# A change to a kernel

A Trainium2 kernel in raw Bass. Each change is traced through the code before it is run; then its result is given, and at the end why.

## The inputs

From the reference program:

~~~python
D_MODEL = 1024
BATCH = 1
SEQ = 256
DEPTH = 2
A_QK_DIM = 64
A_V_DIM = 2 * A_QK_DIM
A_WIDTH = D_MODEL // 2
A_HEADS = A_WIDTH // A_V_DIM
Q_BLOCK = 128
ROPE_THETA = 10000.0
POOL_WINDOWS = (2, 4, 8, 16)
B_WIDTH = D_MODEL // 2
POOL_GROUP = B_WIDTH // len(POOL_WINDOWS)
AB_IN = 3 * A_WIDTH + B_WIDTH
C_DIM = 128
C_HEADS = D_MODEL // C_DIM
C_IN = 4 * D_MODEL
CHUNK = 64
D_FF = ((8 * D_MODEL // 3 + 255) // 256) * 256
ALPHA = (2 * DEPTH) ** 0.25
BETA = (8 * DEPTH) ** -0.25
LN_EPS = 1e-5
N_AB = (DEPTH + 1) // 2
N_C = DEPTH // 2
kernel_name = "diffattn_pool_hgrn2_macaron_deepnorm"
_drawn_inputs = setup_inputs
def setup_inputs(seed: int = 0) -> dict:
    key = jax.random.key(seed)
    ks = jax.random.split(key, 20)
    def n(k, shape, s):
        return jax.random.normal(k, shape, jnp.float32) * s
    x = n(ks[0], (BATCH, SEQ, D_MODEL), 1.0)
    offsets = jax.random.randint(ks[1], (BATCH, 1), 0, 4096, dtype=jnp.int32)
    positions = offsets + jnp.arange(SEQ, dtype=jnp.int32)[None, :]
    return {
        "x": x,
        "positions": positions,
        "ln_gain": 1.0 + n(ks[2], (DEPTH, 3, D_MODEL), 0.05),
        "ln_bias": n(ks[3], (DEPTH, 3, D_MODEL), 0.02),
        "ffn1_w_in": n(ks[4], (DEPTH, D_MODEL, 2 * D_FF), D_MODEL ** -0.5),
        "ffn1_w_out": n(ks[5], (DEPTH, D_FF, D_MODEL), BETA * D_FF ** -0.5),
        "ffn2_w_in": n(ks[6], (DEPTH, D_MODEL, 2 * D_FF), D_MODEL ** -0.5),
        "ffn2_w_out": n(ks[7], (DEPTH, D_FF, D_MODEL), BETA * D_FF ** -0.5),
        "ab_w_in": n(ks[8], (N_AB, D_MODEL, AB_IN), D_MODEL ** -0.5),
        "ab_w_o": n(ks[9], (N_AB, A_WIDTH + B_WIDTH, D_MODEL), BETA * (A_WIDTH + B_WIDTH) ** -0.5),
        "diff_lambda": n(ks[10], (N_AB, 4, A_QK_DIM), 0.1),
        "diff_subln": 1.0 + n(ks[11], (N_AB, A_V_DIM), 0.05),
        "pool_w": n(ks[12], (N_AB, len(POOL_WINDOWS), POOL_GROUP, POOL_GROUP), POOL_GROUP ** -0.5),
        "pool_scale": 1.0 + n(ks[13], (N_AB, B_WIDTH), 0.1),
        "c_w_in": n(ks[14], (N_C, D_MODEL, C_IN), D_MODEL ** -0.5),
        "c_w_o": n(ks[15], (N_C, D_MODEL, D_MODEL), BETA * D_MODEL ** -0.5),
        "c_norm": 1.0 + n(ks[16], (N_C, C_DIM), 0.05),
        "hgrn_gamma": n(ks[17], (DEPTH, D_MODEL), 0.1),
    }
def setup_inputs(seed=0):
    import zlib
    import numpy as np
    out = dict(_drawn_inputs(seed))
    spreads = {}
    factors = {'diff_subln': 5.021, 'pool_scale': 2.676, 'c_norm': 5.266, 'hgrn_gamma': 8.0}
    for name, (base, spread) in spreads.items():
        noise = np.random.default_rng([zlib.crc32(name.encode()), seed]).standard_normal(out[name].shape)
        drawn = base * np.exp(spread * noise) if base else spread * noise
        out[name] = __import__('jax').numpy.asarray(drawn.astype(out[name].dtype))
    for name, factor in factors.items():
        out[name] = (out[name] * factor).astype(out[name].dtype)
    return out
~~~

## The kernel

This version passes the check below. Parts that the changes do not touch are left out, as marked.

~~~python
from contextlib import ExitStack
import concourse.bass as bass
from concourse import mybir
ALU = mybir.AluOpType
ACT = mybir.ActivationFunctionType
AX = mybir.AxisListType
F32 = mybir.dt.float32
F32R = mybir.dt.float32r
I32 = mybir.dt.int32
U8 = mybir.dt.uint8
P = 128
D = 1024
SEQ = 256
TT = SEQ // P
KB = D // P
D_FF = 2816
FC = 256
NC = D_FF // FC
# ... lines 19 to 25 left out
UNIT = 2048
RAW = 3
RING = 6
# ... lines 29 to 34 left out
DEPTH = 2
ALPHA = (2 * DEPTH) ** 0.25
LN_EPS = 1e-5
LAMBDA_INIT = 0.2
# ... lines 39 to 48 left out
C_END = C_MASK + NL * P // 4
ORDER = ("F0", "AB", "F1", "F2", "C", "F3")
def build(nc, x, positions, ln_gain, ln_bias, ffn1_w_in, ffn1_w_out, ffn2_w_in, ffn2_w_out, ab_w_in, ab_w_o,
          diff_lambda, diff_subln, pool_w, pool_scale, c_w_in, c_w_o, c_norm, hgrn_gamma, consts, out):
    with ExitStack() as ctx:
        def sb(name, shape, dt=F32):
            return ctx.enter_context(nc.sbuf_tensor(name, shape, dt))
        def sem(name):
            return ctx.enter_context(nc.semaphore(name))
        raw = sb("raw", [P, RAW, UNIT])
        w_hi = sb("w_hi", [P, RING, UNIT], F32R)
        w_lo = sb("w_lo", [P, RING, UNIT], F32R)
        x_tok = sb("x_tok", [P, TT, D])
        xT_both = sb("xT", [P, KB, 2, SEQ], F32R)
        xT_hi, xT_lo = xT_both[:, :, 0], xT_both[:, :, 1]
        hT_hi = sb("hT_hi", [P, 2, 512], F32R)
        hT_lo = sb("hT_lo", [P, 2, 512], F32R)
        ffn_tok = sb("ffn_tok", [P, 2, TT, FC])
        ln_gb = sb("ln_gb", [P, 2, D])
        arena = sb("arena", [P, 8704])
        decay = sb("decay", [P, TT, 2, N_DECAY, P // 2], F32R)
        ident = sb("ident", [P, P])
        causal = sb("causal", [P, P])
        stats = sb("stats", [P, TT, 2, 6])
        mv = sb("mv", [P, TT, 2])
        veps = sb("veps", [P, TT])
        rstd = sb("rstd", [P, TT])
        mhalf = sb("mhalf", [P, 8])
        cols = sb("cols", [P, 8])
        lam = sb("lam", [P, 8])
        sm_max = sb("sm_max", [P, TT, 2, 2])
        sm_sum = sb("sm_sum", [P, TT, 2, HEADS_A])
        sm_fac = sb("sm_fac", [P, TT, 4])
        eps_sum = sb("eps_sum", [P, TT, HEADS_A])
        pos_f = sb("pos_f", [P, TT])
        ssq = sb("ssq", [P, 2, 8])
        kq_own = sb("kq_own", [P, 2, TT, 2])
        pos_i = sb("pos_i", [P, TT], I32)
        psum = ctx.enter_context(nc.psum_tensor("psum", [P, 8, 512], F32))
        bank = [psum[:, i] for i in (0, 1, 4, 5, 2, 3, 6, 7)]
        pair = [psum[:, 2 * i:2 * i + 2] for i in (0, 2, 1, 3)]
        Y = [bank[0:2], bank[2:4]]
        G = bank[4:6]
        T = bank[6:8]
        PROD = [bank[5], bank[3], bank[2], bank[1], bank[0], bank[6], bank[7]]
        hT_hi_flat, hT_lo_flat = (a[:].rearrange("p a f -> p (a f)") for a in (hT_hi, hT_lo))
        PLAIN, SUMS = RING - 2, RING - 1
# ... lines 96 to 104 left out
        silu_ready, hid_ready, hidT_done, hidT_hi, hidT_lo = (
# ... lines 106 to 113 left out
        y_done, var_ready, rstd_ready, x_ready = sem("y_done"), sem("var_ready"), sem("rstd_ready"), sem("x_ready")
        xT_done, xT_hi_ready, xT_lo_ready = sem("xT_done"), sem("xT_hi_ready"), sem("xT_lo_ready")
        dve_step, act_step, pool_step = sem("dve_step"), sem("act_step"), sem("pool_step")
        out_stored = sem("out_stored")
        S = {n: sem(n) for n in (
            "ab_tables_landed", "pool_tables_landed", "angles_ready", "sincos_ready", "lambda_products", "lambda_exps",
            "rope_done", "u_ready", "v_ready", "qkT_done", "qkT_ready",
            "scores_done", "maxima_ready", "probs_ready", "weights_ready", "weightsT_done", "weightsT_ready", "o_done",
            "eps_ready", "o_squares", "o_rms", "o_ready", "oT_done", "oT_hi", "oT_lo",
            "dT_done", "dT_ready", "poolT_done", "poolT_hi", "poolT_lo",
# ... lines 124 to 130 left out
        AB_CHUNKS = (0, 1, 2, 3)
# ... lines 132 to 134 left out
        C_COLUMN = {"v": 4, "gate": 6}
        KQT_BEFORE_CROSS = (1, 2, 4, 5, 6, 6, 7, 8)
        phases, at = {}, 0
# ... lines 138 to 146 left out
        NORMS = {"F0": (0, 0.5 / ALPHA), "AB": (1, 1.0 / ALPHA), "F1": (2, 0.5 / ALPHA),
                 "F2": (3, 0.5 / ALPHA), "C": (4, 1.0 / ALPHA), "F3": (5, 0.5 / ALPHA)}
        SILUS = {"F0": 0, "F1": 1, "F2": 2, "F3": 3}
# ... lines 150 to 155 left out
        MIX_SLOTS = {"AB": (2, 3, 0, 1, 4, 5) * 2, "C": (2, 3, 0, 1, 4, 5) * 2 + (2, 3, 0, 1, 2, 3, 4, 5)}
        FIRST_PAIR = {"F0": 0, "F1": 1, "F2": 0, "F3": 0}
        slot_of, nth, free_by = [], [], []
# ... lines 159 to 161 left out
        for m, name in enumerate(ORDER):
# ... lines 163 to 165 left out
            for u, kind in enumerate(kinds):
# ... lines 167 to 176 left out
                if name not in FFN:
                    slot = MIX_SLOTS[name][u]
                elif kind in "AB":
                    slot = 2 * ((pairs + FIRST_PAIR[name]) % 2) + (kind == "B")
                    pairs += kind == "B"
                else:
                    slot = PLAIN if kind == "O" else SUMS
# ... lines 184 to 212 left out
        def columns(parts):
            w = D // parts
            return [slice(i * w, (i + 1) * w) for i in range(parts)]
# ... lines 216 to 267 left out
        SUM_PLACES = {name: region(1536 if name == BEFORE_AB else 3584, 4, 512) for name in FFN}
# ... lines 269 to 275 left out
        def _(sp):
            def raw_free(n, i=None):
                last = nth[n - RAW]
                if slot_of[n - RAW] is None:
                    sp.wait_ge(w_sums, last if i is None else i * 2 + last)
                    sp.wait_ge(plain_lo, last if i is None else i * 2 + last)
                else:
                    sp.wait_ge(lo_ready, last if i is None else i * 4 + last)
            def load_gate_up(n_static, i, w, kh, c):
                load_halves(n_static, i, w, kh, 2, 0, c)
            def load_halves(n_static, i, w, kh, parts, g0, c):
                raw_free(n_static, i)
                dst = raw[:, n_static % RAW].rearrange("p (k g f) -> p k g f", k=4, g=2)
# ... lines 289 to 297 left out
            def load_x(t, h):
                cs = x_half(h)
                sp.dma_start(x_tok[:, t, cs], x[0, t * P:(t + 1) * P, cs]).then_inc(x_landed[t][h], 16)
# ... lines 301 to 315 left out
            for name in ORDER:
# ... lines 317 to 336 left out
                else:
                    w_in, w_out, order = ((ab_w_in[0], ab_w_o[0], AB_CHUNKS) if name == "AB"
                                          else (c_w_in[0], c_w_o[0], C_CHUNKS))
                    for j, c in enumerate(order):
                        for kh in range(2):
# ... lines 342 to 345 left out
                            first = (c if name == "AB" else C_COLUMN[c[0]] + c[1]) * 512
# ... lines 347 to 357 left out
            for t, parts in ((0, 2), (1, 4)):
                for q, cs in enumerate(columns(parts)):
# ... lines 360 to 363 left out
                    sp.dma_start(out[0, t * P:(t + 1) * P, cs], x_tok[:, t, cs]).then_inc(out_stored, 16)
            sp.wait_ge(out_stored, 16 * 6)
        @block.scalar
        def _(act):
            steps = [0]
            def step(ins):
                steps[0] += 1
                ins.then_inc(act_step, 1)
                act.wait_ge(act_step, steps[0])
# ... lines 373 to 378 left out
            def split_hi(n):
# ... lines 380 to 383 left out
                nc.scalar.copy(w_hi[:, slot_of[n]], raw[:, n % RAW]).then_inc(hi_ready, 1)
            def split_plain_hi(n):
                landed(n)
                freed(plain_free[nth[n] - 1])
                nc.scalar.copy(w_hi[:, PLAIN, 0:1536], raw[:, n % RAW, 512:]).then_inc(plain_hi, 1)
            def split_sums_hi(name, n):
                act.wait_ge(w_sums, nth[n])
                freed(sums_free[nth[n] - 1])
                nc.scalar.copy(w_hi[:, SUMS], SUM_PLACES[name].rearrange("p a f -> p (a f)")).then_inc(sums_hi, 1)
            def split_hi_piece(n, k):
                act.wait_ge(piece_landed[PIECES * n + k], 16)
                cs = slice(k * 512, (k + 1) * 512)
                nc.scalar.copy(w_hi[:, n, cs], raw[:, n, cs]).then_inc(hi_ready if k == PIECES - 1 else piece_hi, 1)
            def first_block_split():
                act.wait_ge(first_T_done, 1)
                nc.scalar.copy(xT_hi[:, 0, 0:P], Y[0][0][:, 0:P]).then_inc(first_T_hi, 1)
# ... lines 400 to 411 left out
            def hidT_copy(name, c, src):
                f = SILUS[name]
                act.wait_ge(hidT_done, c + (NH * f + 1))
                if f or c:
                    act.wait_ge(hidT_lo, c + NH * f)
# ... lines 417 to 423 left out
            def ffn(name, m):
# ... lines 425 to 460 left out
                last = NC - 2
                for c in range(2, NC - 1):
# ... lines 463 to 475 left out
                    if c == last:
                        act.wait_ge(plain_used, N_PROD * (f + 1))
                        nc.scalar.activation(kept[0], PROD[0], ACT.Copy, scale=NORMS[name][1]).then_inc(copied_out, 1)
# ... lines 479 to 493 left out
                nc.scalar.copy(hT_hi[:, 0], hid_blocks[:, 0:512]).then_inc(hidT_hi, 1)
                split_hi(n)
                split_hi(n + 1)
                for t in range(TT):
# ... lines 498 to 501 left out
                    nc.scalar.copy(tile_half(hT_hi[:, 1], t), tile_half(T[0], t)).then_inc(hidT_hi, 1)
# ... lines 503 to 708 left out
            def log_decay(g):
                par = g % 2
# ... lines 711 to 770 left out
            for q, cs in enumerate(columns(4)):
                if q % 2:
                    act.wait_ge(x_ready, 4 * len(ORDER) - 2 + q + 1)
                    act.dma_start(out[0, P:2 * P, cs], x_tok[:, 1, cs]).then_inc(out_stored, 16)
        @block.vector
        def _(dve):
            steps = [0]
            def step(ins):
                steps[0] += 1
                ins.then_inc(dve_step, 1)
                dve.wait_ge(dve_step, steps[0])
# ... lines 782 to 787 left out
            def split_plain_lo(n):
                dve.wait_ge(plain_hi, nth[n])
                nc.vector.tensor_tensor(w_lo[:, PLAIN, 0:1536], raw[:, n % RAW, 512:],
                                        w_hi[:, PLAIN, 0:1536].bitcast(F32), ALU.subtract).then_inc(plain_lo, 1)
# ... lines 792 to 804 left out
            def split_sums_lo(name, n, halves=False):
                dve.wait_ge(sums_hi, nth[n])
                if halves:
                    for h, signal in enumerate((sums_half, sums_lo)):
                        cs = slice(h * D, (h + 1) * D)
                        nc.vector.tensor_tensor(w_lo[:, SUMS, cs],
                                                SUM_PLACES[name].rearrange("p a f -> p (a f)")[:, cs],
                                                w_hi[:, SUMS, cs].bitcast(F32), ALU.subtract).then_inc(signal, 1)
                    return
                nc.vector.tensor_tensor(w_lo[:, SUMS], SUM_PLACES[name].rearrange("p a f -> p (a f)"),
                                        w_hi[:, SUMS].bitcast(F32), ALU.subtract).then_inc(sums_lo, 1)
            def hidden_sums(name, c):
# ... lines 817 to 820 left out
                nc.vector.tensor_tensor(s1, a21, a22, ALU.add).then_inc(hid_step1, 1)
# ... lines 822 to 826 left out
            def hid_blocks_lo(name, c):
                dve.wait_ge(hidT_hi, c + (SILUS[name] * NH + 1))
                nc.vector.tensor_tensor(hT_lo_flat[:, 0:896], hid_blocks[:, P:], hT_hi_flat[:, 0:896].bitcast(F32),
                                        ALU.subtract).then_inc(hidT_lo, 1)
            def split_lo_piece(n, k):
# ... lines 832 to 835 left out
                cs = slice(k * 512, (k + 1) * 512)
                nc.vector.tensor_tensor(w_lo[:, n, cs], raw[:, n, cs], w_hi[:, n, cs].bitcast(F32), ALU.subtract
                                        ).then_inc(lo_ready if k == PIECES - 1 else piece_lo, 1)
            def first_block_split():
                dve.wait_ge(first_T_hi, 1)
                nc.vector.tensor_tensor(xT_lo[:, 0, 0:P], Y[0][0][:, 0:P], xT_hi[:, 0, 0:P].bitcast(F32), ALU.subtract
                                        ).then_inc(first_T_lo, 1)
            def first_xT_split(t, h, k0=0):
                dve.wait_ge(xT_hi_ready, 2 * h + t + 1)
                dst = (slice(None), slice(4 * h + k0, 4 * h + 4), slice(t * P, (t + 1) * P))
                nc.vector.tensor_tensor(xT_lo[dst], T[t].rearrange("p (k f) -> p k f", k=4)[:, k0:],
                                        xT_hi[dst].bitcast(F32), ALU.subtract).then_inc(xT_lo_ready, 1)
            def xT_split(m, t):
                for h in range(2):
                    dve.wait_ge(xT_hi_ready, 4 * m + 2 * t + h + 1)
                    dst = (slice(None), slice(4 * h, 4 * h + 4), slice(t * P, (t + 1) * P))
                    nc.vector.tensor_tensor(xT_lo[dst], T[h].rearrange("p (k f) -> p k f", k=4),
                                            xT_hi[dst].bitcast(F32), ALU.subtract).then_inc(xT_lo_ready, 1)
            def norm_stats(name, t):
                n, factor = NORMS[name]
                y = Y if name in FFN else Y_MIX[name]
                for h in range(2):
                    dve.wait_ge(y_done, 4 * n + 2 * t + h + 1)
                    xs = x_tok[:, t, h * 512:(h + 1) * 512]
# ... lines 860 to 870 stand in the diff
                n = NORMS[name][0]
                dve.wait_ge(var_ready, 2 * n + t + 1)
                dve.wait_ge(gb_landed, 32 * (n + 1))
                for h in halves:
                    xs = x_tok[:, t, h * 512:(h + 1) * 512]
                    ins = nc.vector.scalar_tensor_tensor(out=xs, in0=xs, scalar=mv[:, t, 0:1],
                                                         in1=ln_gb[:, 0, h * 512:(h + 1) * 512],
                                                         op0=ALU.subtract, op1=ALU.mult)
                step(ins)
            def norm_scale(name, t, parts=columns(2)):
                n = NORMS[name][0]
                dve.wait_ge(rstd_ready, 2 * n + t + 1)
                for cs in parts:
                    nc.vector.scalar_tensor_tensor(out=x_tok[:, t, cs], in0=x_tok[:, t, cs], scalar=rstd[:, t:t + 1],
                                                   in1=ln_gb[:, 1, cs], op0=ALU.mult, op1=ALU.add).then_inc(x_ready, 1)
            def norm(name, t):
                norm_stats(name, t)
                norm_gain(name, t)
                norm_scale(name, t)
            def ffn_hidden(name, t, g, nth, hid):
                dve.wait_ge(silu_ready, nth + (2 * SILUS[name] * NC + 1))
                nc.vector.tensor_tensor(hid, g[:, FC:2 * FC], ffn_tok[:, 0, t], ALU.mult).then_inc(hid_ready, 1)
            def ffn(name, m):
# ... lines 894 to 925 left out
                last = NC - 2
# ... lines 927 to 955 left out
                first = add_to_x(1, slice(0, 512), SUM_PLACES[name][:, 0])
                second = add_to_x(0, slice(0, 512), SUM_PLACES[name][:, 0])
                dve.wait_ge(hidT_hi, NH * f + c)
                nc.vector.tensor_tensor(hT_lo[:, 0], hid_blocks[:, 0:512], hT_hi[:, 0].bitcast(F32), ALU.subtract
                                        ).then_inc(hidT_lo, 1)
# ... lines 961 to 963 left out
                dve.wait_ge(dve_step, first)
# ... lines 965 to 991 left out
            def add_to_x(t, cs, part):
                steps[0] += 1
                nc.vector.tensor_tensor(x_tok[:, t, cs], x_tok[:, t, cs], part, ALU.add).then_inc(dve_step, 1)
                return steps[0]
            def sums_out(name):
                f, factor = SILUS[name], NORMS[name][1]
                nc.vector.scalar_tensor_tensor(out=kept[1], in0=PROD[5], scalar=factor, in1=kept[0],
                                               op0=ALU.mult, op1=ALU.add).then_inc(moved_out, 1)
                dve.wait_ge(moved_out, 2 * f + 1)
                nc.vector.scalar_tensor_tensor(out=kept_both, in0=PROD[6], scalar=factor, in1=kept[1],
                                               op0=ALU.mult, op1=ALU.add).then_inc(moved_out, 1)
            def last_hidT(name, t):
                dve.wait_ge(hidT_hi, NC + t + SILUS[name] * NH)
                nc.vector.tensor_tensor(tile_half(hT_lo[:, 1], t), tile_half(T[0], t),
                                        tile_half(hT_hi[:, 1], t).bitcast(F32), ALU.subtract).then_inc(hidT_lo, 1)
# ... lines 1007 to 1035 left out
            def head_constants():
# ... lines 1037 to 1039 left out
                factor = (1.0 - LAMBDA_INIT) * P ** 0.5
                step(nc.vector.tensor_scalar(cols[:, 0:1], cols[:, 0:1], factor, None, ALU.mult))
            def rope(i, t):
# ... lines 1043 to 1047 left out
                cs = sincos[:, 1, t].unsqueeze(1).to_broadcast([P, 8, 32])
# ... lines 1049 to 1056 left out
                nc.vector.tensor_tensor(o[:, :, 1], o[:, :, 1], tmp[:, :, 1], ALU.add).then_inc(S["rope_done"], 1)
            def mix_ab(m):
# ... lines 1059 to 1083 left out
                for g in range(4):
                    dve.wait_ge(S["poolT_hi"], 2 * (g // 2) + 2)
                    nc.vector.scalar_tensor_tensor(
                        out=xT_lo[:, 4 + g], in0=bank[4 + g // 2][:, (g % 2) * SEQ:(g % 2 + 1) * SEQ],
                        scalar=cols[:, 2 + g:3 + g], in1=xT_hi[:, 4 + g].bitcast(F32),
                        op0=ALU.mult, op1=ALU.subtract).then_inc(S["poolT_lo"], 1)
# ... lines 1090 to 1092 left out
                for t in range(TT):
                    dve.wait_ge(S["o_rms"], t + 1)
                    nc.vector.tensor_tensor(o_tok[:, t].rearrange("p (h f) -> p h f", h=4),
                                            T[t].rearrange("p (h f) -> p h f", h=4),
                                            ssq[:, 1, 4 * t:4 * t + 4].unsqueeze(2).to_broadcast([P, 4, P]),
                                            ALU.mult).then_inc(S["o_ready"], 1)
                for t in range(TT):
                    dve.wait_ge(S["oT_hi"], t + 1)
                    nc.vector.scalar_tensor_tensor(
                        out=xT_lo[:, 0:4, t * P:(t + 1) * P], in0=bank[2 + t].rearrange("p (h f) -> p h f", h=4),
                        scalar=cols[:, 0:1], in1=xT_hi[:, 0:4, t * P:(t + 1) * P].bitcast(F32),
                        op0=ALU.mult, op1=ALU.subtract).then_inc(S["oT_lo"], 1)
# ... lines 1105 to 1116 left out
            def weights(it):
                hp, t = it // 2, it % 2
                hs = slice(2 * hp, 2 * hp + 2)
# ... lines 1120 to 1138 left out
            def lower_bound_args(part):
                cs = slice(part * 256, (part + 1) * 256)
                dve.wait_ge(S["gamma_landed"], 32)
                if part:
                    dve.wait_ge(S["bound_args"], part)
# ... lines 1144 to 1147 left out
            def lower_bound_total(part):
                cs = slice(part * 256, (part + 1) * 256)
# ... lines 1150 to 1153 left out
            def lower_bound(part):
                w = 336 if part == 2 else 344
                cs = slice(part * 344, part * 344 + w)
# ... lines 1157 to 1257 left out
            def decays(g, t):
                gs = slice(g * 256, (g + 1) * 256)
                rest, lb, f = ln_gb[:, 0, gs], ln_gb[:, 1, gs], logf[:, t]
                step(nc.vector.tensor_tensor(f, f, rest, ALU.mult))
                step(nc.vector.tensor_tensor(k_tok[:, t], rest, f, ALU.subtract))
                nc.vector.scalar_tensor_tensor(out=f, in0=f, scalar=1e-18, in1=lb,
                                               op0=ALU.max, op1=ALU.add).then_inc(S["f_ready"], 1)
                dve.wait_ge(S["q_ready"], 2 * g + t + 1)
                for h in range(2):
                    hs = slice(h * P, (h + 1) * P)
# ... lines 1268 to 1350 left out
            def head_gate(i, t, h0, h1):
                dve.wait_ge(S["gate_ready"], 2 * i + t + 1)
                dve.wait_ge(S["head_ready"], 2 * (4 * i + h1 - 1) + t + 1)
                o, hs = o_half[i], slice(h0 * P, h1 * P)
                nc.vector.tensor_tensor(o[:, t, hs], o[:, t, hs], gate[i][:, t, hs], ALU.mult
                                        ).then_inc(S["head_gated"], 1)
            def oT_split(p):
                dve.wait_ge(S["headT_hi"], p + 1)
                dst, src = xT_lo[:, 2 * p:2 * p + 2], xT_hi[:, 2 * p:2 * p + 2]
                nc.vector.scalar_tensor_tensor(out=dst, in0=OT_BANK[p].rearrange("p (h f) -> p h f", h=2), scalar=cols[:, 1:2], in1=src.bitcast(F32),
                                               op0=ALU.mult, op1=ALU.subtract).then_inc(S["headT_lo"], 1)
# ... lines 1362 to 1375 left out
            for m, name in enumerate(ORDER):
# ... lines 1377 to 1384 left out
        def _(pool):
            steps = [0]
            def step(ins):
                steps[0] += 1
                ins.then_inc(pool_step, 1)
                pool.wait_ge(pool_step, steps[0])
            step(nc.gpsimd.memset(ident[:], 1.0))
            nc.gpsimd.affine_select(ident[:], ident[:], [[-1, P]], ALU.is_equal, 0.0, 0, 1).then_inc(ident_ready, 1)
            step(nc.gpsimd.memset(mhalf[:], -0.5))
            def load_gb(n):
                l, j = divmod(n, 3)
                for a, src in enumerate((ln_gain, ln_bias)):
                    pool.dma_start(ln_gb[:, a], src[l, j:j + 1].to_broadcast([P, D])).then_inc(gb_landed, 16)
# ... lines 1398 to 1403 stand in the diff
            with nc.allow_non_contiguous_dma(reason="a few columns of parameters"):
                pool.dma_start(causal[:], consts[:, C_CAUSAL:C_CAUSAL + P]).then_inc(S["ab_tables_landed"], 16)
                pool.dma_start(pos_i[:], positions[0].rearrange("(t p) -> p t", p=P)
                               ).then_inc(S["ab_tables_landed"], 16)
                pool.dma_start(invf, consts[:, C_INVF:C_INVF + 32]).then_inc(S["ab_tables_landed"], 16)
                pool.dma_start(lamv.rearrange("p a b -> p (a b)"),
                               diff_lambda.rearrange("n a b -> n (a b)").to_broadcast([P, 256])
                               ).then_inc(S["ab_tables_landed"], 16)
                pool.dma_start(cols[:, 0:1], diff_subln.rearrange("n p -> p n")).then_inc(S["ab_tables_landed"], 16)
                pool.dma_start(cols[:, 1:2], c_norm.rearrange("n p -> p n")).then_inc(S["pool_tables_landed"], 16)
# ... lines 1414 to 1420 left out
            for n, name in enumerate(ORDER):
                if name == "AB":
                    for t in range(TT):
                        pool.wait_ge(S["eps_ready"], t + 1)
                        pool.wait_ge(S["o_squares"], t + 1)
                        step(nc.gpsimd.tensor_tensor(ssq[:, 0, 4 * t:4 * t + 4], ssq[:, 0, 4 * t:4 * t + 4],
                                                     eps_sum[:, t], ALU.add))
# ... lines 1428 to 1430 left out
                if name == "C":
                    for hd in range(8):
                        pool.wait_ge(S["head_squares"], 2 * hd + 2)
                        cs = slice(2 * (hd % 2), 2 * (hd % 2) + 2)
                        step(nc.gpsimd.tensor_scalar(ssq[:, 0, cs], ssq[:, 0, cs], 1.0 / P, LN_EPS,
                                                     ALU.mult, ALU.add))
                        nc.gpsimd.tensor_tensor(ssq[:, 1, cs], ssq[:, 0, cs], mhalf[:, 0:2], ALU.pow
# ... lines 1438 to 1441 left out
                if name == "AB":
                    for l in range(2):
                        pool.dma_start(gam[:, l], hgrn_gamma[l:l + 1].to_broadcast([P, D])
# ... lines 1445 to 1451 left out
        def _(pe):
            def xT(m, t):
                for h in range(2):
# ... lines 1455 to 1457 left out
                    for k in range(4):
                        ins = nc.tensor.transpose(T[h][:, k * P:(k + 1) * P][:, ORDERED[ORDER[m] == "C"][t]],
                                                  x_tok[:, t, (4 * h + k) * P:(4 * h + k + 1) * P], ident[:])
                    ins.then_inc(xT_done, 1)
            def high_passes(blocks):
                for dst, a_hi, _, b_hi, _, first, _ in blocks:
                    nc.tensor.matmul(dst, a_hi, b_hi, start=first, stop=False)
            def weight_rest_passes(blocks, final=False):
                for dst, a_hi, _, _, b_lo, _, last in blocks:
                    ins = nc.tensor.matmul(dst, a_hi, b_lo, start=False, stop=final and last)
                return ins
            def token_rest_passes(blocks, final=False):
                for dst, _, a_lo, b_hi, _, _, last in blocks:
                    ins = nc.tensor.matmul(dst, a_lo, b_hi, start=False, stop=final and last)
                return ins
            FIRST, SECOND = range(4), range(4, KB)
            def project(n, i, t, g, blocks=range(KB), x_rest=None):
                for kh in range(2):
# ... lines 1476 to 1478 left out
                    count = nth[n + kh] if i is None else i * 4 + nth[n + kh]
                    slot, ts = slot_of[n + kh], slice(t * P, (t + 1) * P)
                    work = [(g, xT_hi[:, kk, ts], xT_lo[:, kk, ts], w_hi[:, slot, kk % 4 * 512:(kk % 4 + 1) * 512],
                             w_lo[:, slot, kk % 4 * 512:(kk % 4 + 1) * 512], kk == 0, kk == KB - 1) for kk in kks]
                    pe.wait_ge(hi_ready, count)
# ... lines 1484 to 1486 left out
                    if x_rest is None:
                        token_rest_passes(work)
                        pe.wait_ge(lo_ready, count)
                        ins = weight_rest_passes(work, True)
                    else:
                        pe.wait_ge(lo_ready, count)
# ... lines 1493 to 1500 left out
            def warm(times):
                pe.wait_ge(warm_ready, 1)
                for _ in range(times):
                    nc.tensor.matmul(Y[1][1][:, 0:P], arena[:, 0:P], arena[:, 0:P], start=True, stop=True)
            def first_xT(t, h):
# ... lines 1506 to 1508 left out
                for k in range(4):
                    alone = t == h == k == 0
                    ins = nc.tensor.transpose((Y[0][0] if alone else T[t])[:, k * P:(k + 1) * P],
                                              x_tok[:, t, (4 * h + k) * P:(4 * h + k + 1) * P], ident[:])
# ... lines 1513 to 1515 left out
            def first_block():
                ts = slice(0, P)
                pe.wait_ge(piece_hi, 1)
                pe.wait_ge(first_T_lo, 1)
                nc.tensor.matmul(G[0], xT_hi[:, 0, ts], w_hi[:, 0, 0:512], start=True, stop=False)
                nc.tensor.matmul(G[0], xT_lo[:, 0, ts], w_hi[:, 0, 0:512], start=False, stop=False)
                pe.wait_ge(piece_lo, 1)
                nc.tensor.matmul(G[0], xT_hi[:, 0, ts], w_lo[:, 0, 0:512], start=False, stop=False)
            def first_piece(n, k, t):
                whole, piece = k == PIECES - 1, (PIECES - 1) * n + k + 1
                kk, ts, cs = 4 * (n % 2) + k, slice(t * P, (t + 1) * P), slice(k * 512, (k + 1) * 512)
                work = [(G[t], xT_hi[:, kk, ts], xT_lo[:, kk, ts], w_hi[:, n, cs], w_lo[:, n, cs], kk == 0, kk == KB - 1)]
                pe.wait_ge(hi_ready if whole else piece_hi, nth[n] if whole else piece)
                pe.wait_ge(xT_hi_ready, 2 * (n % 2) + t + 1)
                high_passes(work)
                pe.wait_ge(xT_lo_ready, 2 * (n % 2) + t + 1)
                token_rest_passes(work)
                pe.wait_ge(lo_ready if whole else piece_lo, nth[n] if whole else piece)
                ins = weight_rest_passes(work, True)
# ... lines 1535 to 1547 left out
                    for t in range(TT):
                        first_piece(0, k, t)
                    if k == 1:
                        for t in range(TT):
                            first_xT(t, 1)
                for t in range(TT):
                    for k in range(PIECES):
                        first_piece(1, k, t)
            def first_chunks(m, n, second=SECOND):
                project(n, None, 0, G[0], x_rest=4 * m + 1)
                project(n + 2, None, 0, G[1], FIRST)
                xT(m, 1)
                project(n + 2, None, 0, G[1], second)
            def rows(n, t, a_hi, a_lo, first, last, free, y, ks, hs, fresh, rest):
                slot = slot_of[n]
                pe.wait_ge(hi_ready, nth[n])
                order = [[(k, h) for k in range(2)] for h in hs] if last else [[(k, h) for k in ks for h in hs]]
                for places in order:
                    work = []
                    for k, h in places:
                        cs = slice(k * D + h * 512, k * D + (h + 1) * 512)
                        work.append((y[t][h], a_hi(k), a_lo(k), w_hi[:, slot, cs], w_lo[:, slot, cs],
                                     first and k == 0 and h in fresh, last and k == 1))
                    high_passes(work)
                    pe.wait_ge(lo_ready, nth[n])
                    weight_rest_passes(work)
                    pe.wait_ge(*rest)
                    ins = token_rest_passes(work, True)
                    if last:
                        ins.then_inc(y_done, 1)
                if free and not last and 1 in ks and 1 in hs:
                    ins.then_inc(unit_used, 1)
            def down(name, n, c, par, t, first, last, ks=(0, 1), hs=(0, 1)):
                count = c + (SILUS[name] * NH + 1) + (t if c == NC - 1 else 0)
                pe.wait_ge(hidT_hi, count)
                o = t * P
# ... lines 1584 to 1589 stand in the diff
            def products(name, n, i, c, which, used=None, first=False, last=False, half=False):
                f, plain = SILUS[name], B_OF[which[0]][0] == PLAIN
                count = nth[n] if i is None else i * 2 + nth[n]
                work = []
                for p in which:
                    slot, part = B_OF[p]
                    ts, cs = slice(A_OF[p] * P, (A_OF[p] + 1) * P), slice(part * 512, (part + 1) * 512)
                    work.append((PROD[p], hT_hi_flat[:, ts], hT_lo_flat[:, ts], w_hi[:, slot, cs], w_lo[:, slot, cs],
                                 first, last and p in ALONE))
                pe.wait_ge(hidT_hi, c + NH * f + 1)
                pe.wait_ge(plain_hi if plain else sums_hi, count)
                high_passes(work)
                if half:
                    pe.wait_ge(sums_half, 1)
                else:
                    pe.wait_ge(plain_lo if plain else sums_lo, count)
                weight_rest_passes(work)
                pe.wait_ge(hidT_lo, c + NH * f + 1)
                ins = token_rest_passes(work, True)
                if used is not None:
                    ins.then_inc(used, 1)
            def hidden_T(name, readings, dst, tiles=(0, 1)):
                pe.wait_ge(hid_ready, readings[-1][0] + (2 * SILUS[name] * NC + 1))
                for t, (_, src) in zip(tiles, readings):
                    for j in range(2):
                        ins = nc.tensor.transpose(dst[:, j * SEQ + t * P:j * SEQ + (t + 1) * P],
                                                  src[:, j * P:(j + 1) * P], ident[:])
                ins.then_inc(hidT_done, 1)
            def loop_chunk(name, s0, i, par, c, last=False):
                f, n = SILUS[name], s0 + 5 + 3 * par
# ... lines 1620 to 1622 left out
                products(name, n + 2, i, c - 1, (0, 1, 2), plain_used, False, last)
                pe.wait_ge(hid_ready, c * 2 + (hid + 1))
                project(n, i, 1, G[0])
                products(name, n + 2, i, c - 1, (4, 6), pairs_done if last else None, False, last)
                hidden_T(name, ((c * 2, ffn_tok[:, 1, 0]), (c * 2 + 1, ffn_tok[:, 1, 1])), G[0])
                products(name, n + 2, i, c - 1, (3, 5), sums_used, False, last)
            def ffn(name, m):
# ... lines 1630 to 1658 left out
                with pe.Fori(0, NPAIR - 1) as i:
                    for par in range(2):
                        loop_chunk(name, s0, i, par, i * 2 + (2 + par))
                for par in range(2):
                    loop_chunk(name, s0, NPAIR - 1, par, NPAIR * 2 + par, par == 1)
                a, c = s0 + FFN_UNITS - 4, NC - 1
                pe.wait_ge(hidT_copied, N_COPY * (f + 1))
                project(a, None, 0, G[0])
                pe.wait_ge(copied_out, 2 * f + 1)
                project(a, None, 1, G[1], FIRST)
                pe.wait_ge(copied_out, 2 * f + 2)
                down(name, a + 2, c - 1, 0, 0, True, False, (0,))
                pe.wait_ge(moved_out, 2 * f + 1)
                hidden_T(name, ((c * 2, ffn_tok[:, 1, 0]),), T[0], (0,))
                down(name, a + 2, c - 1, 0, 0, False, False, (1,))
                down(name, a + 3, c, 1, 0, False, True)
# ... lines 1675 to 1685 stand in the diff
                def scores(it):
                    hp, t = it // 2, it % 2
                    if it >= 2:
                        pe.wait_ge(S["weightsT_ready"], it - 1)
                    for h in range(2):
                        for c in range(2):
                            rs = slice(64 * c, 64 * c + 64)
                            ins = nc.tensor.matmul(score[t][:, c, h], qT[rs, 2 * hp + h, t * P:(t + 1) * P],
                                                   kT[rs, 2 * hp + h, 0:P * (t + 1)], start=True, stop=True)
# ... lines 1695 to 1704 left out
                def outputs(it):
                    hp, t = it // 2, it % 2
                    pe.wait_ge(S["weightsT_ready"], it + 1)
                    for h in range(2):
                        hs = slice((2 * hp + h) * P, (2 * hp + h + 1) * P)
                        for kb in range(t + 1):
                            ins = nc.tensor.matmul(T[t][:, hs], wT[t][:, h, kb], v_tok[:, kb, hs],
# ... lines 1712 to 1714 left out
                def out_rows(t, i, ks=(0, 1), hs=(0, 1)):
                    j = OUT_UNITS["AB"][i]
                    ts = slice(t * P, (t + 1) * P)
                    if j < 2:
                        pe.wait_ge(S["oT_hi"], t + 1)
                        rest = S["oT_lo"], t + 1
                    else:
                        pe.wait_ge(S["poolT_hi"], 2 * j - 2)
                        rest = S["poolT_lo"], 2 * j - 2
                    rows(u0 + i, t, lambda k: xT_hi[:, 2 * j + k, ts], lambda k: xT_lo[:, 2 * j + k, ts],
                         i == 0, i == 3, t == TT - 1, Y_MIX["AB"], ks, hs, (0, 1), rest)
# ... lines 1726 to 1753 left out
                for g in range(4):
                    dst, us = bank[4 + g // 2][:, (g % 2) * SEQ:(g % 2 + 1) * SEQ], slice(g * P, (g + 1) * P)
# ... lines 1756 to 1894 left out
            def out_rows(u0, t, j, ks=(0, 1), hs=(0, 1)):
# ... lines 1896 to 1898 left out
                ts = slice(t * P, (t + 1) * P)
                rows(u0 + j, t, lambda k: xT_hi[:, 2 * j + k, ts], lambda k: xT_lo[:, 2 * j + k, ts],
                     j == 0, j == 3, t == TT - 1, Y_MIX["C"], ks, hs, (0, 1), (S["headT_lo"], j + 1))
            def head_kqT(hd):
                g, hs = hd // 2, slice((hd % 2) * P, (hd % 2 + 1) * P)
# ... lines 1904 to 1914 left out
            def head_exponents(hd):
                g, hs = hd // 2, slice((hd % 2) * P, (hd % 2 + 1) * P)
# ... lines 1917 to 1942 left out
            def head_outputs(hd):
                hs = slice((hd % 4) * P, (hd % 4 + 1) * P)
# ... lines 1945 to 1975 left out
def shape_constants():
# ... lines 1977 to 2002 left out
    for t in range(TT):
        for n, (half, a) in enumerate(zip((None,) + LEVELS + (None, None), [ends] + levels)):
# ... lines 2005 to 2008 left out
            at = np.arange(P)
            if half is not None and half < P // 2:
                b, kind, j = at // 64, at // 32 % 2, at % 32
                at = b * 64 + j // half * 2 * half + (kind ^ t) * half + j % half
# ... lines 2013 to 2020 left out
def kernel(**inputs):
# ... lines 2022 to 2026 left out
    for name in _INS:
        a = np.ascontiguousarray(inputs[name])
        arrays[f"in_{name}"] = a
        args.append(nc.dram_tensor(f"in_{name}", a.shape, mybir.dt.from_np(a.dtype), kind="ExternalInput").ap())
    arrays["shape_constants"] = shape_constants()
    args.append(nc.dram_tensor("shape_constants", (P, C_END), F32, kind="ExternalInput").ap())
    args.append(nc.dram_tensor("out_x", (1, SEQ, D), F32, kind="ExternalOutput").ap())
# ... lines 2034 to 2036 left out
~~~

## The check

Each version is built for the chip and then run in the instruction-level simulator with its race detector on. The run must end, and the outputs must be finite and agree with the reference within bounds. A version can fail by a data race, a semaphore race, a deadlock, NaN or inf, wrong values, a read of memory that it has not written, or a refusal by the build. The simulator fills memory that was never written with NaN and refuses most reads of bytes that still belong to an earlier tile.

## Change 1, to the kernel above

~~~diff
--- before.py
+++ after.py
@@ -860,11 +860,21 @@
                     step(nc.vector.scalar_tensor_tensor(out=xs, in0=y[t][h], scalar=factor, in1=xs,
                                                         op0=ALU.mult, op1=ALU.add))
                     step(nc.vector.bn_stats(stats[:, t, h], xs))
-                step(nc.vector.bn_aggr(mv[:, t], stats[:, t].rearrange("p a b -> p (a b)")))
-                nc.vector.tensor_scalar(veps[:, t:t + 1], mv[:, t, 1:2], 1.0, LN_EPS / ALPHA ** 2, ALU.mult, ALU.add
-                                        ).then_inc(var_ready, 1)
+                nc.vector.bn_aggr(mv[:, t], stats[:, t].rearrange("p a b -> p (a b)")).then_inc(var_ready, 1)
             def final_norm(name, t):
-                norm_stats(name, t)
+                n, factor = NORMS[name]
+                last = slice(3 * 256, D)
+                for h in range(2):
+                    dve.wait_ge(y_done, 4 * n + 2 * t + h + 1)
+                    xs = x_tok[:, t, h * 512:(h + 1) * 512]
+                    step(nc.vector.scalar_tensor_tensor(out=xs, in0=Y[t][h], scalar=factor, in1=xs,
+                                                        op0=ALU.mult, op1=ALU.add))
+                    if h:
+                        dve.wait_ge(y_done, 4 * n + 2 * t + 3)
+                        step(nc.vector.scalar_tensor_tensor(out=x_tok[:, t, last], in0=G[0][:, 0:256], scalar=factor,
+                                                            in1=x_tok[:, t, last], op0=ALU.mult, op1=ALU.add))
+                    step(nc.vector.bn_stats(stats[:, t, h], xs))
+                nc.vector.bn_aggr(mv[:, t], stats[:, t].rearrange("p a b -> p (a b)")).then_inc(var_ready, 1)
                 norm_gain(name, t)
                 norm_scale(name, t, columns(4))
             def norm_gain(name, t, halves=(0, 1)):
@@ -1398,6 +1408,8 @@
             def norm(n):
                 for t in range(TT):
                     pool.wait_ge(var_ready, 2 * n + t + 1)
+                    step(nc.gpsimd.tensor_scalar(veps[:, t:t + 1], mv[:, t, 1:2], 1.0, LN_EPS / ALPHA ** 2,
+                                                 ALU.mult, ALU.add))
                     nc.gpsimd.tensor_tensor(rstd[:, t:t + 1], veps[:, t:t + 1], mhalf[:, 0:1], ALU.pow
                                             ).then_inc(rstd_ready, 1)
             pool.wait_ge(lo_ready, RAW + 1)
@@ -1584,6 +1596,17 @@
                 rows(n, t, lambda k: hT_hi[:, par, k * SEQ + o:k * SEQ + o + P],
                      lambda k: hT_lo[:, par, k * SEQ + o:k * SEQ + o + P], first, last, t == TT - 1, Y, ks, hs, (0,),
                      (hidT_lo, count))
+            def last_quarters(n):
+                slot = slot_of[n]
+                for q, dst in enumerate((Y[1][1][:, 0:256], G[0][:, 0:256])):
+                    work = []
+                    for k in range(2):
+                        ts, at = slice(k * SEQ + P, (k + 1) * SEQ), k * D + 512 + q * 256
+                        work.append((dst, hT_hi[:, 1, ts], hT_lo[:, 1, ts], w_hi[:, slot, at:at + 256],
+                                     w_lo[:, slot, at:at + 256], q == 1 and k == 0, k == 1))
+                    high_passes(work)
+                    weight_rest_passes(work)
+                    token_rest_passes(work, True).then_inc(y_done, 1)
             A_OF = (0, 2, 6, 1, 3, 4, 5)
             B_OF = ((PLAIN, 0), (PLAIN, 2), (PLAIN, 1), (SUMS, 3), (SUMS, 0), (SUMS, 1), (SUMS, 2))
             ALONE = (0, 4, 5, 6)
@@ -1675,11 +1698,16 @@
                 project(a, None, 1, G[1], SECOND)
                 down(name, a + 2, c - 1, 0, 1, False, False, (0,))
                 hidden_T(name, ((c * 2 + 1, ffn_tok[:, 1, 1]),), T[0], (1,))
-                down(name, a + 2, c - 1, 0, 1, False, False, (1,))
-                down(name, a + 3, c, 1, 1, False, True, hs=(0,))
                 if m + 1 < len(ORDER):
+                    down(name, a + 2, c - 1, 0, 1, False, False, (1,))
+                    down(name, a + 3, c, 1, 1, False, True, hs=(0,))
                     xT(m + 1, 0)
-                down(name, a + 3, c, 1, 1, False, True, hs=(1,))
+                    down(name, a + 3, c, 1, 1, False, True, hs=(1,))
+                else:
+                    down(name, a + 2, c - 1, 0, 1, False, False, (1,), (0,))
+                    down(name, a + 3, c, 1, 1, False, True, hs=(0,))
+                    down(name, a + 2, c - 1, 0, 1, False, False, (1,), (1,))
+                    last_quarters(a + 3)
             def mix_ab(m):
                 s0 = phases["AB"]
                 u0 = s0 + 2 * len(AB_CHUNKS)
~~~

### Trace

1. Hunks in order.
 - `norm_stats`: `bn_aggr` now increments `var_ready`; the DVE `veps` instruction and one `step` go.
 - `final_norm`: inlined statistics, with a third wait on `y_done` and an added sum from `G[0][:, 0:256]` into `x_tok[:, t, 768:1024]`.
 - Pool `norm`: writes `veps` from `mv`, stepped, before the `pow`.
 - PE `last_quarters`: two 256-column groups into `Y[1][1]` and `G[0]`, with two `y_done` increments.
 - PE `ffn` tail: other phases keep their order; F3 splits `down(a + 2, ..., (1,))` by half and ends in `last_quarters(a + 3)`.

2. `mv` and `var_ready`. Could `norm_gain` read `mv[:, t, 0:1]` before `bn_aggr` lands? It opens with `dve.wait_ge(var_ready, 2 * n + t + 1)`. For F1 (n=2), t=0 needs 5 and t=1 needs 6; each `bn_aggr` adds one, the fifth being F1's t=0. The increment hangs on the writer itself, so the wait covers the landing. The input `stats` was written by two stepped `bn_stats`. The dropped `step` therefore leaves no uncovered read here.

3. `veps` on Pool. It waits `var_ready`, reads `mv[:, t, 1:2]`, writes `veps[:, t:t+1]`, then `step` waits on `pool_step`; only after that does `pow` read `veps`. The Trainium skill's GPSIMD reference warns that consecutive Pool instructions are no barrier between cores; here a completion wait stands between them anyway. Operands are fp32 SBUF with immediates, the same form as the existing `nc.gpsimd.tensor_scalar(ssq...)`, and there is no PSUM operand. The expression, `1.0` and `LN_EPS / ALPHA ** 2`, is the one removed from DVE. `mhalf` was set under a `step` on this same queue.

4. Can DVE overwrite `mv[:, t]` in the next norm while Pool still reads it? The next `bn_aggr` for that t comes after `norm_scale`'s `dve.wait_ge(rstd_ready, 2 * n + t + 1)`. `rstd_ready` is raised by `pow`, issued after Pool's stepped read of `mv`. The next Pool write of `veps` waits for a later `var_ready`, which itself follows that `rstd_ready` wait, so the old `pow` read is ordered too. Both reuses are ordered. Other users of `veps` could only be in left-out lines.

5. Is `final_norm` called for t=0, where the G add would be wrong? The call is in left-out lines 1377 to 1384. The counts decide it: stores use `((0, 2), (1, 4))`, and ACT waits `4 * len(ORDER) - 2 + q + 1`, so 22 increments precede the final t=1 parts. Five phases give 20, and t=0 gives 2 through `columns(2)`. `final_norm` gives four, so only t=1 uses it.

6. `y_done` in F3 (n=5). Prior value is 20. `down(a + 3, ..., 0, False, True)` gives 21 and 22. `down(a + 3, ..., 1, ..., hs=(0,))` gives 23, q=0 gives 24 and q=1 gives 25. DVE waits 20+2+0+1=23, 24, then 20+2+3=25. All increments come from PE, whose matmuls complete in program order (the Trainium skill's TensorE page). No phase follows, so the extra count disturbs no later wait.

7. Coverage of values. `Y[1][1]` is `bank[3]`. Chunk c-1 is added to all 512 columns: k=0 by `down(..., (0,))` over both halves, k=1 over h=0, then over h=1. Chunk c reaches h=0 through `down`. For h=1, q=0 reads weights at `k*1024+512` for 256 columns, matching `Y[1][1][:, 0:256]`. q=1 reads `k*1024+768`, landing in `G[0]`, which stands for output columns 768 to 1023. DVE first adds factor times all of `Y[1][1]`, stepped, then factor times `G[0]` into `x_tok[:, 1, 768:1024]`, stepped, and only then takes `bn_stats` over the half. Sum complete, nothing counted twice.

8. Token operand: `slice(k * SEQ + P, (k + 1) * SEQ)` is 128:256 and 384:512. The old lambda with o=128 gives the same columns. Index 1 equals par 1 in `down(name, a + 3, c, 1, ...)`. `w_lo` and `hT_lo` are the same F32R operands as before, 256 columns wide.

9. Flags. For `G[0]`, q=1, k=0 has start true only in the high pass; k=1 and both rest passes accumulate. The start clears written bits over all of `G[0]`'s bank, where no other sum is then live. For q=0 start stays false, so `Y[1][1]` keeps its bits. Columns 256:512 of `Y[1][1]` never receive a stop, though `stop=True` is given for 0:256 of that bank. Does the partial reading matter? The Trainium skill's PSUM page says `last_mm` has no observable effect and a synchronised read in the middle of a group is allowed; the wait for 24 synchronises it. How the simulator treats an unstopped half bank is not printed, and a small risk remains.

10. `last_quarters` has no waits. The preceding `down(a + 3, ..., hs=(0,))` on PE waited `hidT_hi` at the count including t=1, `hi_ready` and `lo_ready` at `nth[a+3]`, and `hidT_lo` at that same count. Those cover the whole of each unit and tile, so all four operands have landed.

11. Is `G[0]` free? It held `project(a, None, 0, G[0])`. Its readers are SiLU on ACT and `ffn_hidden`, which waits `silu_ready` before reading `g[:, FC:2 * FC]`. `hidden_T(... c * 2 ...)` waits that `hid_ready`, and the t=1 one waits the next count, both before `last_quarters`. `PROD` lists banks 5,3,2,1,0,6,7, never `bank[4]`, so the copied and moved products do not lie there.

12. Bank conflicts. `bank` maps `Y[1][0]` to PSUM bank 4, `Y[1][1]` to 5 and `G[0]` to 2. After 23, DVE reads 4 while PE writes 5. After 24, DVE reads 5 while PE writes 2. After 25, DVE reads 2 and PE has nothing left. Each overlap is across banks. The DVE add has one PSUM and one SBUF tensor input, which is allowed.

13. `unit_used` for a+2: the rule needs `1 in ks and 1 in hs`. `(1,), (0,)` gives none and `(1,), (1,)` gives one, so the total is unchanged though later. Could unit a+3 wait on it? t=0 already used a+3 before a+2 was released at t=1, so no. F3 ends the loads.

14. The `else` branch runs only for the last m; the others have their former statements in the same order, with `xT(m + 1, 0)` still between halves.

15. Weighing: no fault found. The riskiest new access is the DVE read of `Y[1][1]` beside the PE's write of `G[0]`; `dve.wait_ge(y_done, 4 * n + 2 * t + h + 1)` at 24 and the separate banks close it, with 25 guarding `G[0]`. What remains is the unstopped half bank and the unseen callers. The forecast is a pass.

Verdict before the run: it passes the check (chance of passing: 88 in 100).

### Result

The version passed the check. It also gave the right result on a Trainium2 chip.

## Why change 1 passed

A near version failed with a data race:

~~~text
PsumBankConflict: PSUM bank conflict (core 0): DVE READ(psum) and the earlier PE WRITE(psum) both use PSUM bank 5, partitions 0-31, and nothing orders them: the earlier instruction is PE instruction #4390 and engine DVE is only synchronized with PE instructions through #4384.
Prior Instruction I-9071 :  PE Matmult out=[dt.float32@psum_set+2816:[[4096, 128], [1, 256]]] in=[dt.float32r@w_hi_set+12032:[[12288, 128], [1, 256]], dt.float32r@hT_lo_set+896:[[1024, 128], [1, 128]]] start_tensor_calc=False stop_tensor_calc=True tile_size=(128, 128) tile_position=(0, 0)  update:S[y_done]++1
[cut]
~~~

From that version to this one (the hunks that bear on the fault; 2 others are left out):

~~~diff
--- before.py
+++ after.py
@@ -861,18 +861,21 @@
                                                         op0=ALU.mult, op1=ALU.add))
                     step(nc.vector.bn_stats(stats[:, t, h], xs))
-                nc.vector.bn_aggr(mv[:, t], stats[:, t, 0:2].rearrange("p a b -> p (a b)")).then_inc(var_ready, 1)
+                nc.vector.bn_aggr(mv[:, t], stats[:, t].rearrange("p a b -> p (a b)")).then_inc(var_ready, 1)
             def final_norm(name, t):
                 n, factor = NORMS[name]
-                quarters = columns(4)
-                for part, cs in enumerate((slice(0, 512), quarters[2], quarters[3])):
-                    dve.wait_ge(y_done, 4 * n + 2 * t + part + 1)
-                    h, ys = cs.start // 512, slice(cs.start % 512, (cs.stop - 1) % 512 + 1)
-                    step(nc.vector.scalar_tensor_tensor(out=x_tok[:, t, cs], in0=Y[t][h][:, ys], scalar=factor,
-                                                        in1=x_tok[:, t, cs], op0=ALU.mult, op1=ALU.add))
-                    for q in range(cs.start // 256, cs.stop // 256):
-                        step(nc.vector.bn_stats(stats[:, t, q], x_tok[:, t, quarters[q]]))
+                last = slice(3 * 256, D)
+                for h in range(2):
+                    dve.wait_ge(y_done, 4 * n + 2 * t + h + 1)
+                    xs = x_tok[:, t, h * 512:(h + 1) * 512]
+                    step(nc.vector.scalar_tensor_tensor(out=xs, in0=Y[t][h], scalar=factor, in1=xs,
+                                                        op0=ALU.mult, op1=ALU.add))
+                    if h:
+                        dve.wait_ge(y_done, 4 * n + 2 * t + 3)
+                        step(nc.vector.scalar_tensor_tensor(out=x_tok[:, t, last], in0=G[0][:, 0:256], scalar=factor,
+                                                            in1=x_tok[:, t, last], op0=ALU.mult, op1=ALU.add))
+                    step(nc.vector.bn_stats(stats[:, t, h], xs))
                 nc.vector.bn_aggr(mv[:, t], stats[:, t].rearrange("p a b -> p (a b)")).then_inc(var_ready, 1)
                 norm_gain(name, t)
-                norm_scale(name, t, quarters)
+                norm_scale(name, t, columns(4))
             def norm_gain(name, t, halves=(0, 1)):
                 n = NORMS[name][0]
@@ -1568,16 +1571,14 @@
                 xT(m, 1)
                 project(n + 2, None, 0, G[1], second)
-            def rows(n, t, a_hi, a_lo, first, last, free, y, ks, hs, fresh, rest, parts=1):
-                slot, width = slot_of[n], 512 // parts
+            def rows(n, t, a_hi, a_lo, first, last, free, y, ks, hs, fresh, rest):
+                slot = slot_of[n]
                 pe.wait_ge(hi_ready, nth[n])
-                order = ([[(k, h, q) for k in range(2)] for h in hs for q in range(parts)] if last else
-                         [[(k, h, 0) for k in ks for h in hs]])
+                order = [[(k, h) for k in range(2)] for h in hs] if last else [[(k, h) for k in ks for h in hs]]
                 for places in order:
                     work = []
-                    for k, h, q in places:
-                        at = k * D + h * 512 + q * width
-                        cs = slice(at, at + width)
-                        work.append((y[t][h][:, q * width:(q + 1) * width], a_hi(k), a_lo(k), w_hi[:, slot, cs],
-                                     w_lo[:, slot, cs], first and k == 0 and h in fresh, last and k == 1 and q == parts - 1))
+                    for k, h in places:
+                        cs = slice(k * D + h * 512, k * D + (h + 1) * 512)
+                        work.append((y[t][h], a_hi(k), a_lo(k), w_hi[:, slot, cs], w_lo[:, slot, cs],
+                                     first and k == 0 and h in fresh, last and k == 1))
                     high_passes(work)
                     pe.wait_ge(lo_ready, nth[n])
@@ -1595,5 +1596,16 @@
                 rows(n, t, lambda k: hT_hi[:, par, k * SEQ + o:k * SEQ + o + P],
                      lambda k: hT_lo[:, par, k * SEQ + o:k * SEQ + o + P], first, last, t == TT - 1, Y, ks, hs, (0,),
-                     (hidT_lo, count), parts)
+                     (hidT_lo, count))
+            def last_quarters(n):
+                slot = slot_of[n]
+                for q, dst in enumerate((Y[1][1][:, 0:256], G[0][:, 0:256])):
+                    work = []
+                    for k in range(2):
+                        ts, at = slice(k * SEQ + P, (k + 1) * SEQ), k * D + 512 + q * 256
+                        work.append((dst, hT_hi[:, 1, ts], hT_lo[:, 1, ts], w_hi[:, slot, at:at + 256],
+                                     w_lo[:, slot, at:at + 256], q == 1 and k == 0, k == 1))
+                    high_passes(work)
+                    weight_rest_passes(work)
+                    token_rest_passes(work, True).then_inc(y_done, 1)
             A_OF = (0, 2, 6, 1, 3, 4, 5)
             B_OF = ((PLAIN, 0), (PLAIN, 2), (PLAIN, 1), (SUMS, 3), (SUMS, 0), (SUMS, 1), (SUMS, 2))
@@ -1696,5 +1708,5 @@
                     down(name, a + 3, c, 1, 1, False, True, hs=(0,))
                     down(name, a + 2, c - 1, 0, 1, False, False, (1,), (1,))
-                    down(name, a + 3, c, 1, 1, False, True, hs=(1,), parts=2)
+                    last_quarters(a + 3)
             def mix_ab(m):
                 s0 = phases["AB"]
~~~

The easiest place to break is the last half row of F3. PE closes it in two quarters, and DVE reads the first quarter's sum while PE works on the second. `last_quarters` sends q=0 to `Y[1][1][:, 0:256]` and q=1 to `G[0][:, 0:256]`. The `bank` list makes these PSUM banks 5 and 2. After 24 on `y_done`, DVE reads bank 5 while PE writes bank 2. `dve.wait_ge(y_done, 4 * n + 2 * t + 3)`, which is 25, guards the read of `G[0]`.

The near version kept both quarters in `Y[1][1]` (`y[t][h][:, q * width:(q + 1) * width]`, `parts=2`). The message's write at 2816 is 5 * 512 + 256, the second quarter of bank 5. PE #4390 is the last of six matmuls after #4384, where DVE's knowledge ends. The DVE instruction is not named. It is likely the `scalar_tensor_tensor` over `quarters[2]`, which reads other columns of the same bank.

The deciding rule is in the message and in the Trainium skill's PSUM page: two engines must be ordered by bank and quadrant, and disjoint columns do not help. The `veps` move holds through `var_ready` on `bn_aggr` and the Pool `step`.

The trace in hindsight. The forecast was right. Step 12 decided it, with the counts of step 6. Step 8 is false in "`w_lo` and `hT_lo` are the same F32R operands as before, 256 columns wide": the `hT_lo` slice, 128:256 or 384:512, has 128 columns, and only the weight slice has 256. Step 5 inferred the call of `final_norm` from store counts, since the call is left out. Step 4 relied on the unseen order of the norm calls inside the phases, and step 11 on an unprinted SiLU read of `G[0]`. The pass settles for the simulator the doubt of step 9 about columns without a stop, and those unseen callers. The correct chip result agrees.

To carry over. When a matmul result is split so that VectorE can read one part while TensorE still writes the next, map each part to its physical PSUM bank. Disjoint columns of one bank and quadrant still conflict, so the parts need different banks or quadrants, or the write and the read must be ordered, for example by a wait.
